# A change to a kernel

A Trainium2 kernel in raw Bass. Each change is traced through the code before it is run; then its result is given, and at the end why.

## The inputs

From the reference program:

~~~python
D_MODEL = 1024
BATCH = 1
SEQ = 256
DEPTH = 2
DEC_BATCH = 8
DEC_SEQ = 8
PAST_LEN = 2048
PAGE_SIZE = 128
D_MIX = D_MODEL
D_ATTN = D_MIX // 2
D_HG = D_MIX // 4
D_CONV = D_MIX - D_ATTN - D_HG
HEAD_DIM = 64
N_HEADS = D_ATTN // HEAD_DIM
N_KV_HEADS = 2
D_KV = N_KV_HEADS * HEAD_DIM
WINDOW = 128
ROPE_THETA = 10000.0
HG_DV = 64
HG_HEADS = D_HG // HG_DV
HG_DK = 64
D_FORGET = HG_HEADS * HG_DK
HG_CHUNK = 64
CONV_WIDTH = 3
D_IN = D_ATTN + 2 * D_KV + 2 * D_FORGET + 2 * D_HG + 3 * D_CONV
D_FF = 2816
FFN_RES_WEIGHT = 0.5
N_SUB = 3
RMS_EPS = 1e-6
NEG_BIG = -1e30
kernel_name = 'hymba_hgrn2_swa_conv_macaron_step'
F32 = jnp.float32
_drawn_inputs = setup_inputs
def setup_inputs(seed: int = 0) -> dict:
    key = jax.random.key(seed)
    ks = jax.random.split(key, 24)
    def nrm(k, shape, s):
        return jax.random.normal(k, shape, F32) * s
    win_buf = min(WINDOW, PAST_LEN)
    return {
        'x_prompt': nrm(ks[0], (BATCH, SEQ, D_MODEL), 1.0),
        'x_sample': nrm(ks[1], (DEC_BATCH, DEC_SEQ, D_MODEL), 1.0),
        'cache_k_win': nrm(ks[2], (DEPTH, DEC_BATCH, win_buf, N_KV_HEADS, HEAD_DIM), 1.0),
        'cache_v_win': nrm(ks[3], (DEPTH, DEC_BATCH, win_buf, N_KV_HEADS, HEAD_DIM), 1.0),
        'state_hgrn': nrm(ks[4], (DEPTH, DEC_BATCH, HG_HEADS, HG_DK, HG_DV), 0.5),
        'state_conv': nrm(ks[5], (DEPTH, DEC_BATCH, CONV_WIDTH - 1, D_CONV), 1.0),
        'c_prompt': nrm(ks[6], (BATCH, D_MODEL), 1.0),
        'c_sample': nrm(ks[7], (DEC_BATCH, D_MODEL), 1.0),
        'ada_w': nrm(ks[8], (DEPTH, D_MODEL, N_SUB * 3 * D_MODEL), 0.5 * D_MODEL ** -0.5),
        'ada_b': nrm(ks[9], (DEPTH, N_SUB * 3 * D_MODEL), 0.01),
        'norm_pre': 1.0 + nrm(ks[10], (DEPTH, N_SUB, D_MODEL), 0.05),
        'norm_post': 1.0 + nrm(ks[11], (DEPTH, N_SUB, D_MODEL), 0.05),
        'ffn_w_in': nrm(ks[12], (DEPTH, 2, D_MODEL, 2 * D_FF), D_MODEL ** -0.5),
        'ffn_w_out': nrm(ks[13], (DEPTH, 2, D_FF, D_MODEL), D_FF ** -0.5),
        'mix_w_in': nrm(ks[14], (DEPTH, D_MODEL, D_IN), D_MODEL ** -0.5),
        'mix_w_out': nrm(ks[15], (DEPTH, D_MIX, D_MODEL), D_MIX ** -0.5),
        'attn_sinks': nrm(ks[16], (DEPTH, N_HEADS), 0.5),
        'hgrn_lower_bounds': nrm(ks[17], (DEPTH, D_FORGET), 0.5),
        'hgrn_gnorm': 1.0 + nrm(ks[18], (DEPTH, HG_DV), 0.05),
        'conv_w': nrm(ks[19], (DEPTH, CONV_WIDTH, D_CONV), CONV_WIDTH ** -0.5),
    }
def setup_inputs(seed=0):
    import zlib
    import numpy as np
    out = dict(_drawn_inputs(seed))
    spreads = {}
    factors = {}
    for name, (base, spread) in spreads.items():
        noise = np.random.default_rng([zlib.crc32(name.encode()), seed]).standard_normal(out[name].shape)
        drawn = base * np.exp(spread * noise) if base else spread * noise
        out[name] = __import__('jax').numpy.asarray(drawn.astype(out[name].dtype))
    for name, factor in factors.items():
        out[name] = (out[name] * factor).astype(out[name].dtype)
    return out
~~~

## The kernel

This version passes the check below. Parts that the changes do not touch are left out, as marked.

~~~python
from contextlib import ExitStack
import numpy as np
import concourse.bass as bass
from concourse import mybir
F32 = mybir.dt.float32
F32R = mybir.dt.float32r
ACT = mybir.ActivationFunctionType
ALU = mybir.AluOpType
AX = mybir.AxisListType
P = 128
D = 1024
KT = D // P
DEPTH = 2
TP, NB, TS = 256, 8, 8
T = TP + NB * TS
NS = 1 + NB
DFF = 2816
FT = DFF // P
# ... lines 19 to 26 left out
IT_IN, IT_OUT, IT_MI, IT_MO = 11, 4, 5, 2
W_IN, W_OUT = KT * 256, (FT // 2) * 256
# ... lines 29 to 31 left out
OFF_MO = OFF_MI + IT_MI
OFF_F1I = OFF_MO + IT_MO
OFF_F1O = OFF_F1I + IT_IN
# ... lines 35 to 41 stand in the diff
DIAG = -1
# ... lines 43 to 57 left out
ACT_CHAIN = 7
# ... lines 59 to 65 stand in the diff
    i = np.arange(P)
# ... lines 67 to 102 left out
def trunk(nc, A, O):
    ctx = ExitStack()
    with ctx:
# ... lines 106 to 109 left out
        x = sb("x", [P, KT, T])
        y = sb("y", [P, KT, T])
        sq = sb("sq", [P, KT, T])
        hmh = sb("hmh", [P, KT, T], F32R)
        hml = sb("hml", [P, KT, T], F32R)
# ... lines 115 to 126 left out
        cT = sb("cT", [P, KT, 32])
# ... lines 128 to 145 left out
        PS = ctx.enter_context(nc.psum_tensor("PS", [P, 8, 512], F32))
# ... lines 147 to 187 left out
        s_first = [sem(f"s_first{i}") for i in range(START)]
# ... lines 189 to 191 left out
        s_used = [sem(f"s_used{i}") for i in (0, 1)]
# ... lines 193 to 232 left out
        ev = {}
        for n in ("e f g b d0 e0 z0 ends eb kh0 kh itp it ktp kt gr am ds dss obk oev osq ost orr og oh "
                  "vm dsm s0n rot qk vtp vt sc scd ex exn pt ptd pv pvd ss ssd sex sexn spt sptd spv spvd "
                  "cv cst mixl kvo exd at lbd lbe gs sc0 ob sn rp ssd2 sd ebq dec").split():
# ... lines 237 to 253 left out
        def by_seq(t, k0):
            return t[:, k0:k0 + KT, 1:NS].unsqueeze(3).to_broadcast([P, KT, NB, TS])
# ... lines 256 to 261 left out
        def _(sp):
# ... lines 263 to 267 left out
            for u in range(START):
                if u == START - 1:
                    sp.wait_ge(s_part, 2)
                sp.dma_start(first[u], ADA[(DEPTH - 1) * UNITS + U_C + 4 + u]).then_inc(s_first[u], 16)
# ... lines 272 to 279 left out
            def unit(l, u):
                conditioning(START + l * UNITS + u, ADA[l * UNITS + u])
            def ffn_in(l, f, off, uoff):
                def both(it):
                    for slot in (0, 1):
                        weights(l * ITS + off + it, slot, WIN_[(l * 2 + f) * 2 * IT_IN + it * 2 + slot], W_IN)
                both(0)
# ... lines 287 to 295 stand in the diff
                        unit(l, uoff + 1 + it)
            def ffn_out(l, f, off, uoff):
                with sp.Fori(0, IT_OUT) as it:
                    for slot in (0, 1):
                        weights(l * ITS + off + it, slot, WOUT[(l * 2 + f) * 2 * IT_OUT + it * 2 + slot], W_OUT)
                    if uoff is not None:
                        unit(l, uoff + it)
            with sp.Fori(0, DEPTH) as l:
                ffn_in(l, 0, OFF_F0I, U_A)
                ffn_out(l, 0, OFF_F0O, U_B)
                for it in range(IT_MI):
                    for slot in (0, 1):
                        weights(l * ITS + OFF_MI + it, slot, MIN_[l * 2 * IT_MI + it * 2 + slot], W_IN)
                    if it == 0:
                        unit(l, U_B + 4)
                        unit(l, U_B + 5)
                    unit(l, U_B + 6 + it)
                    if it == 0:
                        sp.wait_ge(s_used[1], l * ITS + OFF_MI + 1)
                        sp.dma_start(kc[:, :, 0:WIN], A["k"][l]).then_inc(s_cache, 16)
                        sp.dma_start(vc[:], A["v"][l]).then_inc(s_cache, 16)
                        sp.dma_start(s0[:], A["s"][l]).then_inc(s_cache, 16)
# ... lines 318 to 327 stand in the diff
                sp.wait_ge(s_x, KT * 3 * DEPTH + k + 2)
                sp.dma_start(O["x"][:, k:k + 2, :], x[:, k:k + 2, :]).then_inc(s_out, 16)
            sp.wait_ge(s_out, 16 * (KT // 2 + 7 * DEPTH))
            sp.wait_ge(s_st, 32 * DEPTH)
        @block.tensor
        def _(pe):
            mm = nc.tensor.matmul
            def mm3(out, slot, col, rhi, rlo, first, last):
                hi, lo = WHI[:, slot, col:col + P], WLO[:, slot, col:col + P]
                mm(out, hi, rhi, start=first, stop=False)
                mm(out, hi, rlo, start=False, stop=False)
                return mm(out, lo, rhi, start=False, stop=last)
            def partial(u, src=None):
                if src is None:
                    pe.wait_ge(s_ada[0], 16 * (u - START + 1))
                    pe.wait_ge(s_ada[1], 16 * (u - START + 1))
                    src = first[6]
                else:
                    pe.wait_ge(s_first[u], 16)
                pe.wait_ge(s_adp, u + 1)
                for i in (0, 1):
                    for j in range(4):
                        k = 2 * j + i
                        last = mm(PS[32 * j:32 * j + 32, 6, 0:256], cT[:, k, :], src[:, k * 256:(k + 1) * 256],
                                  start=(i == 0), stop=(i == 1))
                last.then_inc(s_part, 1)
            def summed(u):
                pe.wait_ge(s_adp, u + 2)
                pe.wait_ge(s_mod, u + 1)
                for i in (0, 1):
                    last = mm(PS[:, 7, 16 * i:16 * i + NS], adp[:, i * P:(i + 1) * P], sel, start=True, stop=True)
                last.then_inc(s_adt, 1)
            def split_ready(slot, g):
                pe.wait_ge(s_hi[slot], g + 2)
                pe.wait_ge(s_lo[slot], g + 2)
            def pair(slot, bank, norm=None, hook=None):
                if norm is not None:
                    pe.wait_ge(s_hls, norm + 1)
                for t in (0, 1):
                    for k in range(KT):
                        if norm is not None and t == 0:
                            pe.wait_ge(s_hml, KT * norm + k + 1)
                        last = mm3(PS[:, bank + t, 0:T], slot, k * 256 + t * P, hmh[:, k, :], hml[:, k, :],
                                   k == 0, k == KT - 1)
                        if hook:
                            hook(t * KT + k)
                last.then_inc(s_used[slot], 1)
            def x_stats(n):
                for k in range(SUMMED):
                    pe.wait_ge(s_sqx, KT * n + k + 1)
# ... lines 378 to 383 left out
            def ffn_in(l, f, off, uoff):
                if uoff is not None:
                    u0 = START + l * UNITS + uoff
                    partial(u0)
                def body(it, n=None):
                    g = l * ITS + off + it
# ... lines 390 to 405 stand in the diff
                    body(it)
                if uoff is not None:
                    summed(u0 + IT_IN)
            def ffn_out(l, f, off, uoff):
                pe.wait_ge(s_hl, (2 * l + f) * IT_IN + (FT // 2 + 1) // 2 + 1)
                hold(pe)
                with pe.Fori(0, IT_OUT) as it:
                    g = l * ITS + off + it
                    if uoff is not None:
                        partial(START + l * UNITS + uoff + it)
                    pe.wait_ge(s_sqp, 4 * (3 * l + 2 * f) + it + 1)
                    for slot in (0, 1):
                        split_ready(slot, g)
                        if slot:
                            pe.wait_ge(s_hl, (2 * l + f + 1) * IT_IN + 1)
                        for t in (0, 1):
                            for i in range(FT // 2):
                                k = slot * (FT // 2) + i
                                last = mm3(PS[:, 4 + t, 0:T], slot, i * 256 + t * P, hh[:, k, :], hl[:, k, :],
                                           k == 0, k == FT - 1)
                        last.then_inc(s_used[slot], 1)
                    if uoff is not None:
                        summed(START + l * UNITS + uoff + it)
            def turn(src, bank, done):
                for t in range(3):
                    for a in (0, 1):
                        w = P if t < 2 else NB * TS
# ... lines 433 to 444 stand in the diff
                last.then_inc(ev["rot"], 1)
# ... lines 446 to 450 left out
            def mixer(l):
# ... lines 452 to 459 left out
                for a in (0, 1):
                    for cp in range(3):
# ... lines 462 to 479 left out
                        if n == 2:
                            pe.wait_ge(ev["kt"], l + 1)
                            hold(pe)
                            for c2 in (0, 1):
                                for b in (0, 1):
                                    for c in (0, 1):
                                        rows = slice(64 * c, 64 * c + 64)
                                        last = mm(PS[:, 4 + c, c2 * 256 + b * P:c2 * 256 + (b + 1) * P],
                                                  ktok[rows, c2, b * P:(b + 1) * P], vtok[rows, c2, b * P:(b + 1) * P],
# ... lines 489 to 495 stand in the diff
                for t in range(NG):
                    for n in (0, 1):
# ... lines 498 to 505 stand in the diff
                hold(pe)
                for c in range(5):
                    rows = slice(64 * (c % 2), 64 * (c % 2) + 64)
                    for a in (0, 1):
# ... lines 510 to 515 left out
                        for e in (0, 1):
                            last = mm(PS[64 * e:64 * e + 64, 4 + c % 2, col:col + CH],
# ... lines 518 to 524 stand in the diff
                for a in (0, 1):
# ... lines 526 to 545 left out
                for a in (0, 1):
                    for e in (0, 1):
                        h = 2 * a + e
# ... lines 549 to 555 stand in the diff
                for b in range(NB):
# ... lines 557 to 566 left out
                for n in (0, 1):
# ... lines 568 to 574 stand in the diff
                for n in (0, 1):
# ... lines 576 to 580 left out
                for s in range(4):
                    kb, n = s // 2, s % 2
                    for t in range(NG):
# ... lines 584 to 590 stand in the diff
                    for kb in (0, 1):
# ... lines 592 to 595 left out
                for n in (0, 1):
                    for g in (0, 1):
                        c0 = (2 * n + g) * P
# ... lines 599 to 605 stand in the diff
                    rows = slice(64 * n, 64 * n + 64)
# ... lines 607 to 615 left out
            for u in range(START):
                partial(u, first[u])
                if u:
                    summed(u - 1)
            summed(START - 1)
            with pe.Fori(0, DEPTH) as l:
                ffn_in(l, 0, OFF_F0I, U_A)
                ffn_out(l, 0, OFF_F0O, U_B)
                y_stats(3 * l, 0)
                partial(START + l * UNITS + U_B + 4)
                x_stats(3 * l + 1)
                summed(START + l * UNITS + U_B + 4)
                partial(START + l * UNITS + U_B + 5)
                for it in range(IT_MI):
                    g = l * ITS + OFF_MI + it
                    split_ready(0, g)
                    pe.wait_ge(s_za, 5 * l + it + 1)
                    pair(0, 0, 3 * l + 1 if it == 0 else None)
# ... lines 634 to 646 left out
                    if it == 0:
                        summed(START + l * UNITS + U_B + 5)
                    partial(START + l * UNITS + U_B + 6 + it)
                    split_ready(1, g)
                    pe.wait_ge(s_zd, 5 * l + it + 1)
                    pair(1, 2)
# ... lines 653 to 655 left out
                    summed(START + l * UNITS + U_B + 6 + it)
# ... lines 657 to 680 stand in the diff
        @block.scalar
        def _(act):
            a_ = nc.scalar.activation
            ch = Chain(act, s_ach, ACT_CHAIN)
            def hi_split(slot, g, width):
                act.wait_ge(s_raw[slot], 16 * (g + 1))
                act.wait_ge(s_used[slot], g + 1)
                a_(WHI[:, slot, 0:width], raw[:, slot, 0:width], ACT.Copy).then_inc(s_hi[slot], 1)
            def ada_copy(u):
                act.wait_ge(s_part, u + 2)
                act.wait_ge(s_adt, u + 1)
                a_(adp[:], PS[:, 6, 0:256], ACT.Copy).then_inc(s_adp, 1)
# ... lines 693 to 702 left out
            def x_rms(n):
                act.wait_ge(s_xs, n + 1)
                for k in range(KT):
                    act.wait_ge(s_x, KT * n + k + 1)
                    a_(sq[:, k, :], x[:, k, :], ACT.Square).then_inc(s_sqx, 1)
                rms(5, rst[:], s_r, 1.0 / D, s_xst, n + 1)
            def x_norm(n, m):
                for k in range(KT):
                    act.wait_ge(s_mt, KT * n + k + 1)
                    a_(hmh[:, k, 0:TP], sq[:, k, 0:TP], ACT.Identity, bias=mod[m][:, 8 + k, 0:1]).then_inc(s_hmh, 1)
                    if k == 0:
                        act.wait_ge(s_ms, n + 1)
                        a_(seq(hmh[:]), pre[:], ACT.Copy).then_inc(s_hms, 1)
            def y_norm(n, bank):
                rms(bank, rst2[:], s_pr, 1.0 / D, s_pst, n + 1)
            def squares(out_tiles, bank, pair_):
                act.wait_ge(s_acc, pair_ + 1)
                a_(sq[:, 0:2, :], PS[:, bank:bank + 2, 0:T], ACT.Square).then_inc(s_sqd, 1)
# ... lines 721 to 730 stand in the diff
                    act.wait_ge(s_used[0], g + 2)
                    act.wait_ge(s_uread, i + 1)
                    a_(sg, PS[:, 0:2, 0:T], ACT.Silu).then_inc(s_gread, 1)
                    hi_split(0, g + 1, width)
                    if uoff is not None:
                        ada_copy(u0 + 1 + it)
                    hi_split(1, g + 1, width)
                    act.wait_ge(s_uread, i + 2)
                    a_(hh[:, bass.ds(it * 2, 2), :], hf, ACT.Copy).then_inc(s_hh, 1)
                with act.Fori(0, IT_IN - 1) as it:
                    body(it, W_IN)
                body(IT_IN - 1, W_OUT)
            def ffn_out(l, f, off, uoff, n):
                exp_set()
                def body(it, width, end=False):
                    g = l * ITS + off + it
                    if width:
                        hi_split(0, g + 1, width)
                    if uoff is not None:
                        ada_copy(START + l * UNITS + uoff + it)
                    act.wait_ge(s_used[1], g + 2)
# ... lines 752 to 754 left out
# ... lines 755 to 762 stand in the diff
                    act.wait_ge(ev["f"], l + 1)
                    a_(zf, zf, ACT.Ln).then_inc(ev["g"], 1)
                if it == 2:
                    act.wait_ge(ev["itp"], l + 1)
                    a_(vtok[:, 0:2, :], PS[:, 4, 0:512], ACT.Copy)
                    a_(vtok[0:64, 2, :], PS[0:64, 5, 0:256], ACT.Copy).then_inc(ev["it"], 1)
                    act.wait_ge(ev["d0"], 2 * l + 1)
                    a_(LV[:, 0:3, :], LV[:, 0:3, :], ACT.Exp).then_inc(ev["e0"], 1)
                    a_(eb, bb, ACT.Exp).then_inc(ev["eb"], 1)
                if it == 3:
                    act.wait_ge(ev["d0"], 2 * l + 2)
                    a_(LV[:, 3:6, :], LV[:, 3:6, :], ACT.Exp).then_inc(ev["e0"], 1)
                    act.wait_ge(ev["kh0"], l + 1)
                    a_(zf, zf, ACT.Exp).then_inc(ev["ends"], 1)
                if it == 4:
                    act.wait_ge(ev["vtp"], l + 1)
                    a_(va[:, 0:2, :], PS[:, 5, 0:256], ACT.Copy)
                    a_(va[0:64, 2, :], PS[0:64, 5, 256:384], ACT.Copy).then_inc(ev["vt"], 1)
            def mixer(l):
# ... lines 782 to 789 stand in the diff
# ... lines 790 to 793 left out
# ... lines 794 to 800 stand in the diff
# ... lines 801 to 803 left out
# ... lines 804 to 810 stand in the diff
                for n in (0, 1):
                    for g in (0, 1):
                        i = 16 + 2 * n + g
# ... lines 814 to 833 stand in the diff
# ... lines 834 to 843 left out
            for k in range(KT):
                a_(sq[:, k, :], x[:, k, :], ACT.Square).then_inc(s_sqx, 1)
            for u in range(START):
                ada_copy(u)
# ... lines 848 to 854 left out
            with act.Fori(0, DEPTH) as l:
                ch.base, ch.n = l * ACT_CHAIN, 0
                hi_split(0, l * ITS, W_IN)
                ada_copy(START + l * UNITS + U_A)
                x_norm(3 * l, 2)
                hi_split(1, l * ITS, W_IN)
                ffn_in(l, 0, OFF_F0I, U_A)
                ffn_out(l, 0, OFF_F0O, U_B, 3 * l)
                y_norm(3 * l, 0)
                ada_copy(START + l * UNITS + U_B + 4)
                hi_split(1, l * ITS + OFF_MI, W_IN)
                x_rms(3 * l + 1)
                x_norm(3 * l + 1, 0)
                ada_copy(START + l * UNITS + U_B + 5)
                for it in range(IT_MI):
                    g = l * ITS + OFF_MI + it
                    if 4 * it == Z_G:
                        silu_set()
                    act.wait_ge(s_used[0], g + 2)
                    a_(z[:, 4 * it:4 * it + 2, :], PS[:, 0:2, 0:T],
                       {Z_F: ACT.Exp, Z_G: ACT.Silu}.get(4 * it, ACT.Copy),
# ... lines 876 to 883 stand in the diff
# ... lines 884 to 890 left out
                act.dma_start(O["ks"][l], kc[:, :, TS:WIN + TS]).then_inc(s_out, 16)
# ... lines 892 to 895 left out
                for it in range(IT_MO):
                    g = l * ITS + OFF_MO + it
                    n = 12 * l + 4 + 2 * it
# ... lines 899 to 919 stand in the diff
                assert ch.n == ACT_CHAIN, ch.n
        @block.vector
        def _(dve):
# ... lines 923 to 925 left out
            def lo_split(slot, g, width):
                dve.wait_ge(s_hi[slot], g + 2)
                tt(WLO[:, slot, 0:width], raw[:, slot, 0:width], WHI[:, slot, 0:width].bitcast(F32),
                   ALU.subtract).then_inc(s_lo[slot], 1)
            def mod_out(u, m, j, bias):
                dve.wait_ge(s_adt, u + 2)
                src = PS[:, 7, 0:32].rearrange("p (i s) -> p i s", i=2)[:, :, 0:NS]
                tt(mod[m][:, bass.ds(j, 2), :], src, bias.unsqueeze(2).to_broadcast([P, 2, NS]), ALU.add)\
                    .then_inc(s_mod, 1)
            def ready(u):
                dve.wait_ge(s_mod, u + 2)
            def group_bias(m, j):
                return par[:, bass.ds(R_AB + 24 * m + j, 2)]
            def gate_ready(m, sub, weight):
                g = mod[m][:, 0:KT, :]
                post = par[:, R_POST + KT * sub:R_POST + KT * (sub + 1)]
                ch.link(stt(g, g, weight, post.unsqueeze(2).to_broadcast([P, KT, NS]), ALU.mult, ALU.mult))
            def scale_ready(m, params):
# ... lines 944 to 950 stand in the diff
                        ALU.mult, ALU.mult).then_inc(s_mt, 1)
                def low(k):
                    dve.wait_ge(s_hmh, KT * n + k + 1)
                    dve.wait_ge(s_mt, KT * n + k + 1)
                    stt(hml[:, k, 0:TP], sq[:, k, 0:TP], mod[m][:, 8 + k, 0:1], hmh[:, k, 0:TP].bitcast(F32),
                        ALU.add, ALU.subtract).then_inc(s_hml, 1)
                scaled(0)
                dve.wait_ge(s_pre, 2 * n + 1)
                done = ch.mark(tt(pre[:], pre[:], rst[:, TP:T].rearrange("p (b t) -> p b t", t=TS).unsqueeze(1)
                                  .to_broadcast([P, KT, NB, TS]), ALU.mult))
# ... lines 961 to 966 stand in the diff
                dve.wait_ge(s_ms, n + 1)
                tt(seq(hml[:]), pre[:], seq(hmh[:].bitcast(F32)), ALU.subtract).then_inc(s_hls, 1)
                for k in range(1, KT):
                    if k + 2 < KT:
                        scaled(k + 2)
                    low(k)
            def y_norm(n, m):
# ... lines 974 to 980 left out
                for k in range(KT):
                    if k + 1 < KT:
# ... lines 983 to 985 left out
            def sum_squares(n):
                for i in range(2):
                    dve.wait_ge(s_sqx, KT * n + SUMMED + 2 + i)
# ... lines 989 to 997 left out
            def ffn_in(l, f, off, uoff, m):
                if uoff is not None:
                    u0 = START + l * UNITS + uoff
                def body(it, width):
                    g = l * ITS + off + it
                    i = (2 * l + f) * IT_IN + it
                    lo_split(0, g + 1, width)
                    dve.wait_ge(s_used[1], g + 2)
                    dve.wait_ge(s_gread, i + 2)
                    dve.wait_ge(s_hl, i + 1)
                    tt(hf, sg, PS[:, 2:4, 0:T], ALU.mult).then_inc(s_uread, 1)
                    if uoff is not None:
                        mod_out(u0 + it, m, 2 * it, group_bias(m, 2 * it))
                    lo_split(1, g + 1, width)
                    dve.wait_ge(s_hh, i + 1)
                    dve.wait_ge(s_uread, i + 2)
                    tt(hl[:, bass.ds(it * 2, 2), :], hf, hh[:, bass.ds(it * 2, 2), :].bitcast(F32),
                       ALU.subtract).then_inc(s_hl, 1)
                with dve.Fori(0, IT_IN - 1) as it:
                    body(it, W_IN)
                body(IT_IN - 1, W_OUT)
                if uoff is not None:
                    mod_out(u0 + IT_IN, m, 2 * IT_IN, group_bias(m, 2 * IT_IN))
            def ffn_out(l, f, off, uoff, m, sub, n):
                ready(START + l * UNITS + (U_A if f == 0 else U_C) + 11)
# ... lines 1023 to 1027 left out
                def body(it, width, end=False):
                    g = l * ITS + off + it
                    if width:
                        lo_split(0, g + 1, width)
                    if uoff is not None and not end:
                        mod_out(START + l * UNITS + uoff + it, 1, 2 * it, group_bias(1, 2 * it))
                    add_squares(4 * n + it)
                    if not end:
                        lo_split(1, g + 1, width)
                with dve.Fori(0, IT_OUT - 1) as it:
                    body(it, W_OUT)
                body(IT_OUT - 1, W_IN if uoff is not None else 0, True)
# ... lines 1040 to 1049 stand in the diff
                if it == 0:
# ... lines 1051 to 1067 left out
                if it in (1, 2):
                    s = it - 1
                    for lv in range(3 * s, 3 * s + 3):
                        h = 1 << lv
                        b3 = bb.rearrange("p (n w) -> p n w", w=2 * h)
                        last = tt(LV[:, lv, :].rearrange("p (n w) -> p n w", w=2 * h), b3,
                                  b3[:, :, h - 1:h].to_broadcast([P, 2 * T // (2 * h), 2 * h]), ALU.subtract)
# ... lines 1075 to 1099 left out
            def mixer(l):
                dve.wait_ge(ev["rp"], 3 * l + 3)
                n = 0
                for a in (0, 1):
                    for cp in range(3):
# ... lines 1105 to 1111 left out
                        for e in (0, 1):
                            dve.wait_ge(ev["am"], 12 * l + 2 * n + e + 1)
                            v.tensor_reduce(AT[rows, 2 * a + e, cp, :],
                                            am[rows, e, 0:w * CH].rearrange("p (i t) -> p t i", t=CH),
# ... lines 1116 to 1121 stand in the diff
                              bd.unsqueeze(1).unsqueeze(1).to_broadcast([P, 2, 2, P]), ALU.mult)
# ... lines 1123 to 1131 left out
                v.tensor_copy(SC0[:, :, 128:129], sink)
# ... lines 1133 to 1147 stand in the diff
                    rows = slice(64 * e, 64 * e + 64)
# ... lines 1149 to 1168 left out
                    last = tt(s0[:, a], s0[:, a], PS[:, a, :].rearrange("p (b v) -> p b v", v=64), ALU.add)
# ... lines 1170 to 1176 stand in the diff
                               msks, ALU.mult, ALU.add)
# ... lines 1178 to 1181 left out
                zo, zr = z[:, Z_Q:Z_Q + 2, :], z[:, Z_I:Z_I + 2, :]
# ... lines 1183 to 1189 stand in the diff
                tt(s3, s3, den[:, 16:20].unsqueeze(2).to_broadcast([P, 4, 192]), ALU.mult).then_inc(ev["sexn"], 1)
                dve.wait_ge(ev["oh"], l + 1)
                dve.wait_ge(ev["og"], l + 1)
                tt(hml[:, 4:6, :], zo, hmh[:, 4:6, :].bitcast(F32), ALU.subtract).then_inc(ev["mixl"], 1)
                dve.wait_ge(ev["cst"], l + 1)
                tt(hml[:, 6:8, :], z[:, Z_CC:Z_CC + 2, :], hmh[:, 6:8, :].bitcast(F32),
# ... lines 1196 to 1204 stand in the diff
            dve.wait_ge(s_load, 16 * 4)
# ... lines 1206 to 1209 left out
            tt(lbt[:, 0:DEPTH, :], lb2[:], lbt[:, 2:3, :].to_broadcast([P, DEPTH, 2]), ALU.subtract)\
# ... lines 1211 to 1218 left out
            for d in range(DEPTH):
                if d:
                    ch2.link(tt(lbt[:, 2, :], lbt[:, 2, :], lbt[:, d, :], ALU.add))
                ch2.link(tt(lb2[:, d, :], lbt[:, 2, :], lbt[:, 0, :], ALU.subtract))
            sum_squares(0)
            for u in range(START):
                mod_out(u, 2, 8 + 2 * u, par2[:, DEPTH - 1, R_AB + 56 + 2 * u:R_AB + 58 + 2 * u])
            ready(START - 1)
            scale_ready(2, par2[:, DEPTH - 1, :]).then_inc(ev["gs"], 1)
# ... lines 1228 to 1238 stand in the diff
                y_norm(3 * l, 0)
                sum_squares(3 * l + 1)
                lo_split(1, l * ITS + OFF_MI, W_IN)
                x_norm(3 * l + 1, 0)
# ... lines 1243 to 1248 stand in the diff
                    if it == 3:
# ... lines 1250 to 1252 left out
                    if it == 0:
                        mod_out(START + l * UNITS + U_B + 5, 1, 10, group_bias(1, 10))
                    mod_out(START + l * UNITS + U_B + 6 + it, 1, 12 + 2 * it, group_bias(1, 12 + 2 * it))
# ... lines 1256 to 1262 stand in the diff
                scale_ready(1, par).then_inc(ev["gs"], 1)
                dve.wait_ge(ev["gs"], 3 * l + 3)
                ch.link(v.memset(acc[:], 0.0))
                for it in range(IT_MO):
                    g = l * ITS + OFF_MO + it
# ... lines 1268 to 1287 stand in the diff
                assert ch.n == DVE_CHAIN, ch.n
        @block.gpsimd
        def _(pool):
# ... lines 1291 to 1293 left out
            for s in (*s_hi, *s_lo, *s_used, s_part, s_adp, s_adt, s_mod, s_gread, s_uread, s_hl,
# ... lines 1295 to 1299 left out
            pool.sem_inc(s_x, KT)
            rs2 = rst2[:, TP:T].rearrange("p (b t) -> p b t", t=TS).unsqueeze(1).to_broadcast([P, KT, NB, TS])
# ... lines 1302 to 1339 left out
            with pool.Fori(0, DEPTH) as l:
# ... lines 1341 to 1346 left out
                for t0, n, w in ((0, TP // CH, CH), (TP, NB, TS)):
                    b4 = bb.rearrange("p (a t) -> p a t", a=2)[:, :, t0:t0 + n * w]\
                        .rearrange("p a (n w) -> p a n w", w=w)
                    last = tt(zf[:, :, t0:t0 + n * w].rearrange("p a (n w) -> p a n w", w=w),
                              b4[:, :, :, w - 1:w].to_broadcast([P, 2, n, w]), b4, ALU.subtract)
# ... lines 1352 to 1459 left out
~~~

## The check

Each version is built for the chip and then run in the instruction-level simulator with its race detector on. The run must end, and the outputs must be finite and agree with the reference within bounds. A version can fail by a data race, a semaphore race, a deadlock, NaN or inf, wrong values, a read of memory that it has not written, or a refusal by the build. The simulator fills memory that was never written with NaN and refuses most reads of bytes that still belong to an earlier tile.

## Change 1, to the kernel above

~~~diff
--- before.py
+++ after.py
@@ -35,7 +35,6 @@
 ITS = OFF_F1O + IT_OUT
 START = 8
 UNITS = 36
-U_MIX = 23
 U_A, U_B, U_C = 0, 12, 24
 Z_F, Z_Q, Z_I, Z_K, Z_V, Z_A, Z_CC, Z_CH, Z_G, Z_B = 0, 2, 4, 6, 7, 8, 12, 14, 16, 18
 NZ = 20
@@ -59,7 +58,6 @@
 DVE_CHAIN = 45
 POOL_CHAIN = 13
 SUMMED = 5
-MIXER_UNITS = 13
 SEG = TP + 2 + NB * (TS + 2)
 def constants():
     c = np.zeros((P, NC_), np.float32)
@@ -287,9 +285,6 @@
                 if uoff is not None:
                     unit(l, uoff)
                     unit(l, uoff + 1)
-                else:
-                    for s in range(MIXER_UNITS - 4, MIXER_UNITS):
-                        unit(l, U_MIX + s)
                 with sp.Fori(1, IT_IN) as it:
                     both(it)
                     if uoff is not None:
@@ -318,10 +313,9 @@
                 for it in range(IT_MO):
                     for slot in (0, 1):
                         weights(l * ITS + OFF_MO + it, slot, MOUT[l * 2 * IT_MO + it * 2 + slot], W_IN)
-                    for s in range(MIXER_UNITS - 4):
-                        if (s > 0) == it:
-                            unit(l, U_MIX + s)
-                ffn_in(l, 1, OFF_F1I, None)
+                    if it == 0:
+                        unit(l, U_B + 11)
+                ffn_in(l, 1, OFF_F1I, U_C)
                 ffn_out(l, 1, OFF_F1O, None)
             sp.wait_ge(s_xs, 3 * DEPTH + 1)
             for k in range(0, KT, 2):
@@ -390,16 +384,12 @@
                     split_ready(0, g)
                     pe.wait_ge(s_gread, (2 * l + f) * IT_IN + it + 1)
                     pair(0, 0, n)
-                    if uoff is None and n is not None:
-                        between(l, MIXER_UNITS - 1)
                     if uoff is not None:
                         summed(u0 + it)
                         partial(u0 + 1 + it)
                     split_ready(1, g)
                     pe.wait_ge(s_uread, (2 * l + f) * IT_IN + it + 1)
                     pair(1, 2)
-                    if uoff is None and n is not None:
-                        between(l, MIXER_UNITS)
                 body(0, 3 * l + 2 * f)
                 hold(pe)
                 with pe.Fori(1, IT_IN) as it:
@@ -433,12 +423,6 @@
                         out = PS[0:w, bank + t // 2, (t % 2) * 256 + a * P:(t % 2) * 256 + (a + 1) * P]
                         last = nc.tensor.transpose(out, src(a)[:, t * P:t * P + w], ident)
                 last.then_inc(done, 1)
-            def between(l, s):
-                u = START + l * UNITS + U_MIX + s
-                if s:
-                    summed(u - 1)
-                if s < MIXER_UNITS:
-                    partial(u)
             def rotated(tiles):
                 for n, t in enumerate(tiles):
                     last = mm(PS[:, 4 + n, 0:T], rotm, z[:, t, :], start=True, stop=True)
@@ -489,7 +473,9 @@
                                                   start=True, stop=True)
                             last.then_inc(ev["ds"], 1)
                         if n == 4:
-                            between(l, 0)
+                            partial(START + l * UNITS + U_B + 11)
+                        if n == 5:
+                            summed(START + l * UNITS + U_B + 11)
                 pe.wait_ge(ev["rp"], 3 * l + 3)
                 pe.wait_ge(ev["am"], 12 * (l + 1))
                 hold(pe)
@@ -498,8 +484,8 @@
                         rows = slice(64 * n, 64 * n + 64)
                         last = mm(PS[:, 2 * n + t // 2, (t % 2) * 256:(t % 2 + 1) * 256],
                                   z[rows, Z_A + t, P:TP], z[rows, Z_K, 0:TP], start=True, stop=True)
-                last.then_inc(ev["sc"], 1)
-                between(l, 1)
+                    if t % 2:
+                        last.then_inc(ev["sc"], 1)
                 pe.wait_ge(ev["dss"], l + 1)
                 pe.wait_ge(ev["at"], 12 * (l + 1))
                 pe.wait_ge(ev["ebq"], l + 1)
@@ -518,7 +504,6 @@
                                       vtok[rows, c // 2, a * P + 64 * e:a * P + 64 * e + 64],
                                       AT[rows, 2 * a + e, c // 2, :], start=(c in (0, 4)), stop=True)
                 last.then_inc(ev["ob"], 1)
-                between(l, 2)
                 pe.wait_ge(s_cache, 48 * (l + 1))
                 pe.wait_ge(ev["scd"], 3 * l + 1)
                 hold(pe)
@@ -549,7 +534,6 @@
                         last = mm(PS[64 * e:64 * e + 64, a, :], ktok[0:64, 2, 64 * h:64 * h + 64],
                                   vm[:, h].rearrange("p b v -> p (b v)"), start=True, stop=True)
                 last.then_inc(ev["dsm"], 1)
-                between(l, 3)
                 pe.wait_ge(ev["scd"], 3 * l + 3)
                 pe.wait_ge(ev["qk"], l + 1)
                 hold(pe)
@@ -568,7 +552,6 @@
                     for t in range(NG):
                         last = nc.tensor.transpose(PS[:, 4 + n, t * P:(t + 1) * P], SC0[:, NG * n + t, 0:P], ident)
                 last.then_inc(ev["pt"], 1)
-                between(l, 4)
                 pe.wait_ge(ev["s0n"], l + 1)
                 pe.wait_ge(ev["ptd"], 3 * l + 1)
                 hold(pe)
@@ -584,7 +567,6 @@
                         last = nc.tensor.transpose(PS[:, 2 + s, t * P:(t + 1) * P],
                                                    SC1[:, NG * n + t, kb * P:(kb + 1) * P], ident)
                 last.then_inc(ev["pt"], 1)
-                between(l, 5)
                 pe.wait_ge(ev["ptd"], 3 * l + 2)
                 hold(pe)
                 for n in (0, 1):
@@ -599,7 +581,6 @@
                         nc.tensor.transpose(PS[:, 4, c0:c0 + P], SS[:, n, g, 0:WIN], ident)
                         last = nc.tensor.transpose(PS[0:64, 5, c0:c0 + P], SS[:, n, g, WIN:192], ident)
                 last.then_inc(ev["pt"], 1)
-                between(l, 6)
                 pe.wait_ge(ev["ptd"], 3 * l + 3)
                 hold(pe)
                 for n in (0, 1):
@@ -657,24 +638,27 @@
                 mixer(l)
                 for it in range(IT_MO):
                     g = l * ITS + OFF_MO + it
+                    split_ready(0, g)
                     if it == 0:
-                        pe.wait_ge(ev["mixl"], 3 * (l + 1))
+                        pe.wait_ge(ev["mixl"], 4 * l + 3)
+                        for ks in (range(4, KT), range(4)):
+                            if ks[0] == 0:
+                                pe.wait_ge(ev["mixl"], 4 * (l + 1))
+                            for t in (0, 1):
+                                for k in ks:
+                                    last = mm3(PS[:, t, 0:T], 0, k * 256 + t * P, hmh[:, k, :], hml[:, k, :],
+                                               k == 4, k == 3)
+                        last.then_inc(s_used[0], 1)
                     else:
                         pe.wait_ge(s_sqp, 12 * l + 6)
-                    split_ready(0, g)
-                    pair(0, 0)
-                    between(l, MIXER_UNITS - 6 + 2 * it)
+                        pair(0, 0)
                     split_ready(1, g)
                     if it == 1:
                         pe.wait_ge(s_sqp, 12 * l + 7)
                     pair(1, 2)
-                    if it < IT_MO - 1:
-                        between(l, MIXER_UNITS - 5 + 2 * it)
                 y_stats(3 * l + 1, 4)
-                between(l, MIXER_UNITS - 3)
                 x_stats(3 * l + 2)
-                between(l, MIXER_UNITS - 2)
-                ffn_in(l, 1, OFF_F1I, None)
+                ffn_in(l, 1, OFF_F1I, U_C)
                 ffn_out(l, 1, OFF_F1O, None)
                 y_stats(3 * l + 2, 0)
                 x_stats(3 * l + 3)
@@ -721,10 +705,7 @@
                 return a_(y[:, out_tiles, :], PS[:, bank:bank + 2, 0:T], ACT.Copy)
             def ffn_in(l, f, off, uoff):
                 silu_set()
-                if uoff is None:
-                    copy_u(l, MIXER_UNITS - 1)
-                else:
-                    u0 = START + l * UNITS + uoff
+                u0 = START + l * UNITS + uoff
                 def body(it, width):
                     g = l * ITS + off + it
                     i = (2 * l + f) * IT_IN + it
@@ -755,8 +736,6 @@
                 with act.Fori(0, IT_OUT - 1) as it:
                     body(it, W_OUT)
                 body(IT_OUT - 1, W_IN if uoff is not None else 0, True)
-            def copy_u(l, s):
-                ada_copy(START + l * UNITS + U_MIX + s)
             def forget(l, it):
                 zf = z[:, Z_F:Z_F + 2, :]
                 if it == 1:
@@ -782,8 +761,7 @@
                 act.wait_ge(ev["ktp"], l + 1)
                 a_(ktok[:, 0:2, :], PS[:, 4, 0:512], ACT.Copy)
                 a_(ktok[0:64, 2, :], PS[0:64, 5, 0:256], ACT.Copy).then_inc(ev["kt"], 1)
-                for s in range(2):
-                    copy_u(l, s)
+                ada_copy(START + l * UNITS + U_B + 11)
                 act.wait_ge(ev["cv"], l + 1)
                 a_(hmh[:, 6:8, :], z[:, Z_CC:Z_CC + 2, :], ACT.Copy).then_inc(ev["cst"], 1)
                 act.wait_ge(ev["ob"], l + 1)
@@ -794,7 +772,6 @@
                 act.wait_ge(ev["ex"], 2 * l + 1)
                 for h in range(NH):
                     a_(SC1[:, h, :], SC1[:, h, :], ACT.Exp, bias=mx[:, 8 + h:9 + h], accum_out=den[:, 8 + h:9 + h])
-                copy_u(l, 2)
                 act.wait_ge(ev["oev"], 2 * (l + 1))
                 a_(z[:, Z_I:Z_I + 2, :], z[:, Z_Q:Z_Q + 2, :], ACT.Square).then_inc(ev["osq"], 1)
                 act.wait_ge(ev["ex"], 2 * l + 2)
@@ -804,7 +781,6 @@
                 act.wait_ge(ev["ost"], l + 1)
                 ch.link(a_(z[:, Z_I:Z_I + 2, :], PS[:, 4:6, 0:T], ACT.Ln, bias=EPS, scale=1.0 / HD))
                 a_(z[:, Z_I:Z_I + 2, :], z[:, Z_I:Z_I + 2, :], ACT.Exp, scale=-0.5).then_inc(ev["orr"], 1)
-                copy_u(l, 3)
                 act.wait_ge(ev["pt"], 3 * l + 1)
                 a_(PT[:, 0:2, :], PS[:, 4:6, :], ACT.Copy).then_inc(ev["ptd"], 1)
                 act.wait_ge(ev["sex"], l + 1)
@@ -814,20 +790,17 @@
                         last = a_(SS[:, n, g, :], SS[:, n, g, :], ACT.Exp, bias=mx[:, i:i + 1],
                                   accum_out=den[:, i:i + 1])
                 last.then_inc(ev["exd"], 1)
-                copy_u(l, 4)
                 act.wait_ge(ev["og"], l + 1)
                 a_(hmh[:, 4:6, :], z[:, Z_Q:Z_Q + 2, :], ACT.Copy).then_inc(ev["oh"], 1)
                 act.wait_ge(ev["pv"], 3 * l + 1)
                 a_(hmh[:, 0:4, 0:P], PS[:, 0, :].rearrange("p (a t) -> p a t", a=4), ACT.Copy).then_inc(ev["pvd"], 1)
                 act.wait_ge(ev["pt"], 3 * l + 2)
                 a_(PT[:, :, :], PS[:, 2:6, :], ACT.Copy).then_inc(ev["ptd"], 1)
-                copy_u(l, 5)
                 act.wait_ge(ev["pt"], 3 * l + 3)
                 a_(PC, PS[:, 4, :], ACT.Copy)
                 a_(PN, PS[0:64, 5, :], ACT.Copy).then_inc(ev["ptd"], 1)
                 act.wait_ge(ev["pv"], 3 * l + 2)
                 a_(hmh[:, 0:4, P:TP], PS[:, 1, :].rearrange("p (a t) -> p a t", a=4), ACT.Copy).then_inc(ev["pvd"], 1)
-                copy_u(l, 6)
                 act.wait_ge(ev["pv"], 3 * l + 3)
                 for a in range(4):
                     last = a_(hmh[:, a, TP:T].rearrange("p (b t) -> p b t", t=TS),
@@ -876,8 +849,11 @@
                        scale=-1.0 if 4 * it == Z_F else 1.0).then_inc(s_za, 1)
                     hi_split(0, g + 1, W_IN)
                     ada_copy(START + l * UNITS + U_B + 6 + it)
+                    if it == 4:
+                        forget(l, it)
                     hi_split(1, g + 1, W_IN)
-                    forget(l, it)
+                    if it < 4:
+                        forget(l, it)
                 exp_set()
                 mixer(l)
                 act.wait_ge(ev["dss"], l + 1)
@@ -899,21 +875,18 @@
                     act.wait_ge(s_used[0], g + 2)
                     squares(slice(4 * it, 4 * it + 2), 0, n).then_inc(s_sqp, 1)
                     hi_split(0, g + 1, W_IN)
-                    copy_u(l, MIXER_UNITS - 6 + 2 * it)
                     act.wait_ge(s_used[1], g + 2)
                     squares(slice(4 * it + 2, 4 * it + 4), 2, n + 1).then_inc(s_sqp, 1)
                     if it < IT_MO - 1:
                         hi_split(1, g + 1, W_IN)
-                        copy_u(l, MIXER_UNITS - 5 + 2 * it)
                 y_norm(3 * l + 1, 4)
-                copy_u(l, MIXER_UNITS - 3)
                 hi_split(1, l * ITS + OFF_F1I, W_IN)
                 x_rms(3 * l + 2)
                 x_norm(3 * l + 2, 1)
-                copy_u(l, MIXER_UNITS - 2)
                 act.wait_ge(s_out, 16 * 7 * (l + 1))
                 act.wait_ge(s_st, 32 * (l + 1))
-                ffn_in(l, 1, OFF_F1I, None)
+                ada_copy(START + l * UNITS + U_C)
+                ffn_in(l, 1, OFF_F1I, U_C)
                 ffn_out(l, 1, OFF_F1O, None, 3 * l + 2)
                 y_norm(3 * l + 2, 0)
                 x_rms(3 * l + 3)
@@ -944,7 +917,7 @@
                 sc = mod[m][:, 16:24, :]
                 pre = params[:, R_PRE + KT * m:R_PRE + KT * (m + 1)]
                 return stt(sc, sc, 1.0, pre.unsqueeze(2).to_broadcast([P, KT, NS]), ALU.add, ALU.mult)
-            def x_norm(n, m):
+            def x_norm(n, m, also=None):
                 dve.wait_ge(s_r, n + 1)
                 def scaled(k):
                     stt(sq[:, k, 0:TP], x[:, k, 0:TP], mod[m][:, 16 + k, 0:1], rst[:, 0:TP],
@@ -961,6 +934,8 @@
                 scaled(1)
                 ch.wait(done)
                 tt(pre[:], pre[:], by_seq(mod[m], 8), ALU.add).then_inc(s_ms, 1)
+                if also:
+                    also()
                 low(0)
                 scaled(2)
                 dve.wait_ge(s_hms, n + 1)
@@ -1040,10 +1015,6 @@
                 if uoff is not None:
                     it = IT_OUT - 1
                     mod_out(START + l * UNITS + uoff + it, 1, 2 * it, group_bias(1, 2 * it))
-            def between(l, s):
-                if s:
-                    m, j = (1, 22) if s == 1 else (2, 2 * (s - 2))
-                    mod_out(START + l * UNITS + U_MIX + s - 1, m, j, group_bias(m, j))
             def forget(l, it):
                 zf = z[:, Z_F:Z_F + 2, :]
                 zq1 = z[:, Z_Q:Z_Q + 2, :].rearrange("p a t -> p (a t)")
@@ -1116,6 +1087,7 @@
                                             AX.X, ALU.add).then_inc(ev["at"], 1)
                         n += 1
                 dve.wait_ge(ev["at"], 12 * (l + 1))
+                mod_out(START + l * UNITS + U_B + 11, 1, 22, group_bias(1, 22))
                 dve.wait_ge(ev["ds"], l + 1)
                 for c in (0, 1):
                     last = tt(DS[:, :, c], PS[:, 4 + c, :].rearrange("p (c a v) -> p c a v", c=2, a=2),
@@ -1133,15 +1105,13 @@
                 v.tensor_copy(SC1[:, :, 256:257], sink)
                 v.tensor_copy(SS[:, :, :, 192:193],
                               par[:, R_SINKS:R_SINKS + 2].unsqueeze(2).unsqueeze(3).to_broadcast([P, 2, 2, 1]))
-                dve.wait_ge(ev["sc"], l + 1)
-                for i in range(4):
+                for i in (0, 2, 1, 3):
+                    dve.wait_ge(ev["sc"], 2 * l + i % 2 + 1)
                     last = stt(SC1[:, 2 * i:2 * i + 2, 0:256], PS[:, i, :].rearrange("p (h k) -> p h k", h=2), SCALE,
                                mskp.unsqueeze(1).to_broadcast([P, 2, 256]), ALU.mult, ALU.add)
                 last.then_inc(ev["scd"], 1)
                 dve.wait_ge(ev["scd"], 3 * l + 1)
                 v.tensor_reduce(mx[:, 8:16], SC1, AX.X, ALU.max, negate=True).then_inc(ev["ex"], 1)
-                between(l, 1)
-                between(l, 2)
                 dve.wait_ge(ev["obk"], l + 1)
                 dve.wait_ge(ev["oev"], 2 * l + 1)
                 for e in (0, 1):
@@ -1170,7 +1140,6 @@
                 last.then_inc(ev["s0n"], 1)
                 tt(SC1[:, :, 0:256], SC1[:, :, 0:256], den[:, 8:16].unsqueeze(2).to_broadcast([P, 8, 256]),
                    ALU.mult).then_inc(ev["ssd"], 1)
-                between(l, 3)
                 dve.wait_ge(ev["ss"], l + 1)
                 for n in (0, 1):
                     last = stt(SS[:, n, :, 0:192], PS[:, 2 + n, 0:384].rearrange("p (g k) -> p g k", g=2), SCALE,
@@ -1183,7 +1152,6 @@
                 dve.wait_ge(ev["orr"], l + 1)
                 ch.link(stt(zo, zo, par[:, R_GN:R_GN + 1], zr, ALU.mult, ALU.mult))
                 tt(zo, zo, z[:, Z_G:Z_G + 2, :], ALU.mult).then_inc(ev["og"], 1)
-                between(l, 4)
                 dve.wait_ge(ev["exd"], 2 * l + 2)
                 ch.link(v.reciprocal(den[:, 16:20], den[:, 16:20]))
                 s3 = SS.rearrange("p n g k -> p (n g) k")[:, :, 0:192]
@@ -1196,9 +1164,9 @@
                    ALU.subtract).then_inc(ev["mixl"], 1)
                 for blk in (0, 1):
                     dve.wait_ge(ev["pvd"], 3 * l + blk + 1)
-                    tt(hml[:, 0:4, blk * P:(blk + 1) * P], PS[:, blk, :].rearrange("p (a t) -> p a t", a=4),
-                       hmh[:, 0:4, blk * P:(blk + 1) * P].bitcast(F32), ALU.subtract)
-                    between(l, 5 + blk)
+                    last = tt(hml[:, 0:4, blk * P:(blk + 1) * P], PS[:, blk, :].rearrange("p (a t) -> p a t", a=4),
+                              hmh[:, 0:4, blk * P:(blk + 1) * P].bitcast(F32), ALU.subtract)
+                last.then_inc(ev["mixl"], 1)
                 dve.wait_ge(ev["pvd"], 3 * l + 3)
                 tt(seq(hml[:, 0:4, :]), PS[:, 2, 0:256].rearrange("p (b a t) -> p a b t", a=4, t=TS),
                    seq(hmh[:, 0:4, :].bitcast(F32)), ALU.subtract).then_inc(ev["mixl"], 1)
@@ -1228,11 +1196,10 @@
             dve.wait_ge(ev["gs"], 1)
             with dve.Fori(0, DEPTH) as l:
                 ch.base, ch.n = l * DVE_CHAIN, 0
-                lo_split(0, l * ITS, W_IN)
                 v.tensor_copy(lbc[:, 0, :], lb2[:, l, :])
                 ts(lbc[:, 1, :], lb2[:, l, :], -1.0, 1.0, ALU.mult, ALU.add)
                 ch.link(v.tensor_copy(par[:], par2[:, l, :]))
-                x_norm(3 * l, 2)
+                x_norm(3 * l, 2, lambda: lo_split(0, l * ITS, W_IN))
                 lo_split(1, l * ITS, W_IN)
                 ffn_in(l, 0, OFF_F0I, U_A, 0)
                 ffn_out(l, 0, OFF_F0O, U_B, 0, 0, 3 * l)
@@ -1243,6 +1210,8 @@
                 mod_out(START + l * UNITS + U_B + 4, 1, 8, group_bias(1, 8))
                 for it in range(IT_MI):
                     g = l * ITS + OFF_MI + it
+                    if it == 4:
+                        forget(l, it)
                     lo_split(0, g + 1, W_IN)
                     dve.wait_ge(s_used[1], g + 2)
                     v.tensor_copy(z[:, 4 * it + 2:4 * it + 4, :], PS[:, 2:4, 0:T]).then_inc(s_zd, 1)
@@ -1256,7 +1225,8 @@
                     lo_split(1, g + 1, W_IN)
                     if it == 3:
                         sines(l, 1)
-                    forget(l, it)
+                    if it < 4:
+                        forget(l, it)
                 mixer(l)
                 ready(START + l * UNITS + U_B + 11)
                 gate_ready(1, 1, 1.0)
@@ -1268,20 +1238,14 @@
                     n = 12 * l + 4 + 2 * it
                     add_squares(n)
                     lo_split(0, g + 1, W_IN)
-                    between(l, MIXER_UNITS - 6 + 2 * it)
                     add_squares(n + 1)
                     if it < IT_MO - 1:
-                        between(l, MIXER_UNITS - 5 + 2 * it)
                         lo_split(1, g + 1, W_IN)
                 y_norm(3 * l + 1, 1)
                 sum_squares(3 * l + 2)
                 lo_split(1, l * ITS + OFF_F1I, W_IN)
-                between(l, MIXER_UNITS - 3)
                 x_norm(3 * l + 2, 1)
-                between(l, MIXER_UNITS - 2)
-                between(l, MIXER_UNITS - 1)
-                ffn_in(l, 1, OFF_F1I, None, 2)
-                between(l, MIXER_UNITS)
+                ffn_in(l, 1, OFF_F1I, U_C, 2)
                 ffn_out(l, 1, OFF_F1O, None, 2, 2, 3 * l + 2)
                 y_norm(3 * l + 2, 2)
                 sum_squares(3 * l + 3)
~~~

### Trace

1. The hunks, in order.
- Constants: `U_MIX` and `MIXER_UNITS` go.
- SP: the mixer loads only unit `U_B + 11`. The second `ffn_in` now gets `U_C`.
- PE: `between` is removed. `partial`/`summed` of `U_B + 11` sit at n == 4 and n == 5 (banks 6, 7). `ev["sc"]` counts two per layer. The first MO product is split into k 4..7 and then 0..3 (banks 0, 1), waiting on `mixl`.
- ACT: `copy_u` is removed. `ada_copy(U_B + 11)` and `ada_copy(U_C)` are added. `forget(l, 4)` moves before `hi_split(1)`.
- DVE: `between` is removed. `mod_out(U_B + 11)` is added after `at`. The `sc` waits are reordered, and `mixl` gets a fourth increment. `lo_split(0)` moves inside `x_norm`. `forget(l, 4)` moves to the head of its trip.

2. Unit numbering. Before, 23 + 0..12 covered 23..35. Now `U_B + 11` = 23, and `ffn_in` with `U_C` = 24 takes 24 and 25 before its loop, then `uoff + 1 + it` for it 1..10, which is 26..35. PE `body(it)` runs `summed(24 + it)` and `partial(25 + it)`, and afterwards `summed(u0 + IT_IN)` = 35. ACT copies 24 once, then `u0 + 1 + it` = 25..35. DVE runs `mod_out(24 + it, 2, 2 * it)` for 0..10, then 35 at j = 22. All four engines visit 23..35 once each, in order.

3. Counts on banks 6 and 7. `s_part`, `s_adp`, `s_adt` and `s_mod` are in a list that Pool walks at the start. Its increment is not printed, but `ada_copy(u)` waiting for `s_part >= u + 2` fits a start value of 1. `partial(23)` then waits for `s_adp >= 24`, so unit 22 has been copied out of bank 6. `summed(23)` waits for `s_adp >= 25` and `s_mod >= 24`, so bank 7 was read for unit 22. `partial(24)` waits for `s_adp >= 25`. No write meets an unread copy.

4. Does the mixer deadlock at n == 5? `summed(23)` needs ACT's `ada_copy(23)`, which comes after the ktok copies. PE has already waited for `ev["kt"]` at n == 2, and `partial(23)` was issued at n == 4. The `s_mod` for unit 22 comes from DVE's MI trip 4, before its mixer. SP issues unit 23 after the two loads of MO trip 0. Their buffers are released by splits of MI trip 4's weights, made in ACT and DVE trip 3. DVE's `mod_out(23)` follows all twelve `at` and needs only `summed(23)`. There is no cycle among these.

5. `ev["sc"]`. `NG` is 4 by the four 128-column transposes into one bank. At t = 1, banks 0 and 2 are whole; at t = 3, banks 1 and 3. DVE takes i in (0, 2, 1, 3) and waits for `2 * l + i % 2 + 1`: 2l+1 for banks 0 and 2, 2l+2 for banks 1 and 3. For l = 1 the values are 3 and 4. The Trainium skill's TensorE page states that matmuls complete in program order, so the increment on the n = 1 matmul covers n = 0. While DVE reads bank 0, PE's remaining score matmuls write only banks 1 and 3. SC1 slices are disjoint, and `last` is still the final DVE instruction.

6. `mixl` and the split product. Increments per layer: hml 4:6, hml 6:8, the two block subtractions, and the sequence part, which makes 4, all from DVE. At 4l+3, hml 4:8 is written, and hmh 4:8 was waited for by DVE through `oh` and the waits for `og` and `cst`. Are banks 0 and 1 free then? DVE waited for `pvd` 3l+1 and 3l+2, so ACT has read both, and the third increment follows DVE's own reads. Bank 2 is still being read, but the early matmuls write only 0 and 1.

7. The accumulation flags: for each t, k = 4 starts and k = 3 stops. `mm3` starts only on its first matmul. The groups for t = 0 and t = 1 are open together in different banks, so neither start clears the other's bits. `k == 3` falls at the last k of the second range. `s_used[0]` is incremented once after both. `split_ready(0, g)` now precedes the `mixl` wait and depends on nothing in the product. The following `pair(1, 2)` comes after 4(l+1), so bank 2's reader is done.

8. Removed waits. Did `between` close any other PSUM hazard? After `ob` comes an explicit wait on `scd`; after `dsm`, `scd` and `qk`; after the first `pt`, `s0n` and `ptd` 3l+1; then `ptd` 3l+2; then `ptd` 3l+3. The old `summed` waits reached DVE's previous `between`, for instance the one before `ss`, so they did not cover the SS reads of banks 2 and 3 either. In F1, `pair(0, 0, n)` still waits for `s_hls`, which follows `x_norm`, `y_norm` and the squares of MO.

9. F1 start. ACT's `ada_copy(U_C)` comes after `x_norm` and the output waits. PE runs `partial(24)` first, then `pair(0, 0, n)`, which needs only `x_norm`; `summed(24)` then waits for ACT. SP's unit 25 waits for the single buffer `first[6]`, freed by `partial(24)`. This is the order of F0. mod[2] is last read for shift and scale by the layer's first `x_norm`, long before, and `ffn_out` waits through `ready(... U_C + 11)`.

10. `lo_split` inside `x_norm(3l, 2)`. It waits for `s_hi[0]`, which ACT raises before `ada_copy(U_A)` and before its own `x_norm`. ACT needs `s_mt` 1 and 2 and `s_ms`, all issued before the split. `scaled(2)` comes after, and the split needs nothing from ACT's k = 2. The chain count does not change, since neither `between` nor the split links.

11. `forget(l, 4)`. On ACT it waits for `vtp`. PE's trip 4 uses splits from trip 3 and `zd` of trip 3, and ACT's `ada_copy(22)` stays ahead. So PE can reach any transpose of that trip. On DVE the body for trip 4 is left out. It now precedes the copy of z 18:20, so a wait there for Pool work on those tiles cannot be ruled out, but no printed line shows one.

12. Weighing. The riskiest new access is the early product into banks 0 and 1, closed by the third `mixl` increment after the block reads of `PS[:, blk, :]`. No printed step leads to a failure; the left-out `forget` on DVE is the main remaining risk, as a deadlock. The forecast is a pass.

Verdict before the run: it passes the check (chance of passing: 82 in 100).

### Result

The version passed the check.

## Why change 1 passed

A near version failed with a data race:

~~~text
PsumBankConflict: PSUM bank conflict (core 0): PE WRITE(PS) and the earlier DVE READ(PS) both use PSUM bank 0, partitions 0-31, and nothing orders them: the earlier instruction is DVE instruction #280 and engine PE is only synchronized with DVE instructions through #279.
Prior Instruction I-4840 : DVE TensorTensor wait:S[e_pvd]>=R[DVE_tmp_4164] out=[dt.float32r@hml_set:[[2560, 128], [320, 4], [1, 128]]] in=[dt.float32@PS_set:[[4096, 128], [1, 512]], dt.float32@hmh_set:[[2560, 128], [320, 4], [1, 128]]] op=AluOpType.subtract 
[cut]
~~~

From that version to this one:

~~~diff
--- before.py
+++ after.py
@@ -641,8 +641,8 @@
                     split_ready(0, g)
                     if it == 0:
-                        pe.wait_ge(ev["mixl"], 3 * l + 2)
+                        pe.wait_ge(ev["mixl"], 4 * l + 3)
                         for ks in (range(4, KT), range(4)):
                             if ks[0] == 0:
-                                pe.wait_ge(ev["mixl"], 3 * (l + 1))
+                                pe.wait_ge(ev["mixl"], 4 * (l + 1))
                             for t in (0, 1):
                                 for k in ks:
@@ -1165,6 +1165,7 @@
                 for blk in (0, 1):
                     dve.wait_ge(ev["pvd"], 3 * l + blk + 1)
-                    tt(hml[:, 0:4, blk * P:(blk + 1) * P], PS[:, blk, :].rearrange("p (a t) -> p a t", a=4),
-                       hmh[:, 0:4, blk * P:(blk + 1) * P].bitcast(F32), ALU.subtract)
+                    last = tt(hml[:, 0:4, blk * P:(blk + 1) * P], PS[:, blk, :].rearrange("p (a t) -> p a t", a=4),
+                              hmh[:, 0:4, blk * P:(blk + 1) * P].bitcast(F32), ALU.subtract)
+                last.then_inc(ev["mixl"], 1)
                 dve.wait_ge(ev["pvd"], 3 * l + 3)
                 tt(seq(hml[:, 0:4, :]), PS[:, 2, 0:256].rearrange("p (b a t) -> p a b t", a=4, t=TS),
~~~

The place most easily broken is the early MO product. PE now starts `mm3(PS[:, t, 0:T], ...)` into banks 0 and 1 while DVE's mixer tail is still finishing. DVE reads those same banks in `tt(hml[:, 0:4, blk * P:(blk + 1) * P], PS[:, blk, :]...)`.

In the near version PE waited only for `3 * l + 2`, which the two earlier increments (hml 4:6 and hml 6:8) satisfy. The block subtractions came after them and incremented nothing. The message names this pair: PE's write and the DVE `TensorTensor` subtract that waits on `e_pvd` and reads PSUM bank 0. PE was synchronized with DVE only through #279, and the read is #280.

In this version `last.then_inc(ev["mixl"], 1)` follows both block reads, and PE waits for `4 * l + 3`. The second half waits for `4 * (l + 1)`, which covers the sequence part. Before the change PE waited for the whole `3 * (l + 1)`, whose last increment came after the block reads.

The deciding rule is in the message, and the Trainium skill's PSUM page agrees: two engines on one bank and quadrant need a semaphore between them.

The trace in hindsight. The forecast was right. Step 6 decided it: four `mixl` increments per layer, the third after DVE's reads of banks 0 and 1, so 4l+3 orders PE's write. One sentence of step 9 is false for ACT: "This is the order of F0." In F0, ACT runs `ada_copy(START + l * UNITS + U_A)` before `x_norm(3 * l, 2)`, while in F1 `ada_copy(START + l * UNITS + U_C)` comes after `x_norm(3 * l + 2, 1)`; the step's argument does not need the two orders to agree. Recounted: units 23 to 35 are visited once each, and `sc` reaches 2l+1 and 2l+2. Step 3 rests on the unprinted Pool increment of the unit semaphores, and step 11 on DVE's partly left-out `forget`. Step 5 takes `NG` as 4 from the transposes, and the printed banks 0 to 3 agree. The pass settles step 11's doubt about a deadlock in the simulator; a chip was not run.

To carry over. To carry over, for a matmul started earlier on PSUM banks that another engine still reads: count the increments of the semaphore it waits for and check that one is attached to the last read of those banks, to a later compute instruction or drain of the reading engine, or to a later instruction of an engine that has waited for that read, and is included in the waited value.
